# A change to a kernel

A Trainium2 kernel in raw Bass. Each change is traced through the code before it is run; then its result is given, and at the end why.

## The inputs

From the reference program:

~~~python
D_MODEL = 2048
BATCH = 1
SEQ = 256
DEPTH = 1
MEM_LEN = 256
GRID_W = 64
N_MIXERS = 4
GROUP_W = D_MODEL // N_MIXERS
ML_HEADS = 4
ML_DH = GROUP_W // ML_HEADS
ML_CHUNK = 64
ML_CONV = 3
HG_HEADS = 4
HG_DK = GROUP_W // HG_HEADS
HG_CHUNK = 16
FN_GROUPS = 4
FN_CH = GROUP_W // FN_GROUPS
NA_HEADS = 8
NA_DH = GROUP_W // NA_HEADS
NA_KH = 8
NA_KW = 16
XA_HEADS = 4
XA_DH = D_MODEL // XA_HEADS
MOE_GROUPS = 4
MOE_PER_GROUP = 8
MOE_EXPERTS = MOE_GROUPS * MOE_PER_GROUP
MOE_TOPK = 2
MOE_FF = D_MODEL // 4
MOE_BLOCK = 128
EPS = 1e-6
F32 = jnp.float32
IN_SIZES = (GROUP_W, GROUP_W, GROUP_W, GROUP_W, 4 * ML_HEADS,
            GROUP_W, GROUP_W, GROUP_W, GROUP_W, GROUP_W,
            GROUP_W,
            GROUP_W, GROUP_W, GROUP_W)
IN_W = 13 * GROUP_W + 4 * ML_HEADS
kernel_name = 'hybrid_parallel_heads_hmoe_encoder'
_drawn_inputs = setup_inputs
def setup_inputs(seed: int = 0) -> dict:
    key = jax.random.key(seed)
    ks = jax.random.split(key, 24)
    nrm = lambda k, shape, scale: jax.random.normal(k, shape, F32) * scale
    gain = lambda k, shape: 1.0 + 0.02 * jax.random.normal(k, shape, F32)
    gate_base = jnp.tile(jnp.concatenate([jnp.zeros((ML_HEADS,), F32), jnp.linspace(3.0, 6.0, ML_HEADS, dtype=F32)]), 2)
    dsc = D_MODEL ** -0.5
    return {
        'x': nrm(ks[0], (BATCH, SEQ, D_MODEL), 1.0),
        'mem': nrm(ks[1], (BATCH, MEM_LEN, D_MODEL), 1.0),
        'norm_mix': gain(ks[2], (DEPTH, D_MODEL)),
        'norm_cross': gain(ks[3], (DEPTH, D_MODEL)),
        'norm_ffn': gain(ks[4], (DEPTH, D_MODEL)),
        'norm_final': gain(ks[5], (D_MODEL,)),
        'norm_mem': gain(ks[6], (D_MODEL,)),
        'w_in': nrm(ks[7], (DEPTH, D_MODEL, IN_W), dsc),
        'mlstm_conv': nrm(ks[8], (DEPTH, ML_CONV, 2 * GROUP_W), ML_CONV ** -0.5),
        'mlstm_gate_bias': gate_base[None, :] + nrm(ks[9], (DEPTH, 4 * ML_HEADS), 0.1),
        'hgrn_lower_bound': nrm(ks[10], (DEPTH, GROUP_W), 0.1),
        'na_rpb': nrm(ks[11], (DEPTH, NA_HEADS, 2 * NA_KH - 1, 2 * NA_KW - 1), 0.05),
        'group_gain': gain(ks[12], (DEPTH, D_MODEL)),
        'w_out': nrm(ks[13], (DEPTH, D_MODEL, D_MODEL), dsc),
        'xa_wq': nrm(ks[14], (DEPTH, D_MODEL, D_MODEL), dsc),
        'xa_wk': nrm(ks[15], (DEPTH, D_MODEL, D_MODEL), dsc),
        'xa_wv': nrm(ks[16], (DEPTH, D_MODEL, D_MODEL), dsc),
        'xa_wo': nrm(ks[17], (DEPTH, D_MODEL, D_MODEL), dsc),
        'moe_router_group': nrm(ks[18], (DEPTH, D_MODEL, MOE_GROUPS), dsc),
        'moe_router_expert': nrm(ks[19], (DEPTH, D_MODEL, MOE_EXPERTS), dsc),
        'moe_w1': nrm(ks[20], (DEPTH, MOE_EXPERTS, D_MODEL, MOE_FF), dsc),
        'moe_w3': nrm(ks[21], (DEPTH, MOE_EXPERTS, D_MODEL, MOE_FF), dsc),
        'moe_w2': nrm(ks[22], (DEPTH, MOE_EXPERTS, MOE_FF, D_MODEL), MOE_FF ** -0.5),
    }
def setup_inputs(seed=0):
    import zlib
    import numpy as np
    out = dict(_drawn_inputs(seed))
    spreads = {}
    factors = {'norm_cross': 8.0, 'norm_final': 7.543, 'norm_mem': 8.0, 'na_rpb': 2.695, 'norm_ffn': 8.0}
    for name, (base, spread) in spreads.items():
        noise = np.random.default_rng([zlib.crc32(name.encode()), seed]).standard_normal(out[name].shape)
        drawn = base * np.exp(spread * noise) if base else spread * noise
        out[name] = jnp.asarray(drawn.astype(out[name].dtype))
    for name, factor in factors.items():
        out[name] = (out[name] * factor).astype(out[name].dtype)
    return out
~~~

## The kernel

This version passes the check below. Parts that the changes do not touch are left out, as marked.

~~~python
from contextlib import ExitStack
import numpy as np
import concourse.bass as bass
from concourse import mybir
ALU = mybir.AluOpType
ACT = mybir.ActivationFunctionType
AX = mybir.AxisListType
F32 = mybir.dt.float32
I32 = mybir.dt.int32
U32 = mybir.dt.uint32
U8 = mybir.dt.uint8
P = 128
D = 2048
KT = D // P
T = 256
NT = T // P
GW = 512
NH = 4
CH = 4
NCH = KT // CH
RING_A = 4
FF = 512
NE = 32
NG = 4
PG = NE // NG
ECH = 12
EB = 64
OVK = (T - EB) // EB
OVB = (2 * T) // (EB + 1)
SLOTS = 2 * T
EPS = 1e-6
GRID_W = 64
NA_H = 8
NA_D = 64
NA_KW = 16
RPB_R, RPB_C = 15, 31
XA_H = 4
XA_D = D // XA_H
NEG = -1.0e30
LOWEST = -3.0e38
W_IN = [
    ("mq", True, 0, 1.0), ("mk", True, 512, 1.0), ("mv", False, 1024, 1.0), ("mo", False, 1536, 1.0),
    ("hq", True, 2064, 1.0), ("hff", True, 2576, 1.0), ("hfb", True, 3088, 1.0), ("hi", False, 3600, 1.0),
    ("hg", False, 4112, 1.0), ("fu", True, 4624, 1.0), ("nq", True, 5136, NA_D ** -0.5), ("nk", True, 5648, 1.0),
    ("nv", False, 6160, 1.0),
]
G_COL = 2048
G_IN = len(W_IN)
G_WK, G_WV, G_WO, G_WQ, G_XO = G_IN, G_IN + 4, G_IN + 8, G_IN + 12, G_IN + 16
HG_LEVELS = 8
def constants():
    c = np.arange(P)
    ang = 2 * np.pi * np.outer(c, c) / P
    s = np.arange(T)
    angs = 2 * np.pi * np.outer(s, s) / T
    norm = 1.0 / np.sqrt(T * P)
    tok = lambda m: m.reshape(NT, P, T).transpose(1, 0, 2).reshape(P, NT * T)
    dft = np.concatenate([np.cos(ang), np.sin(ang), tok(np.cos(angs) * norm), tok(-np.sin(angs) * norm)], 1)
    flip = np.eye(P)[::-1]
    fwd = np.where(c[:, None] <= c[None, :], 0.0, NEG)
    bwd = np.where(c[:, None] >= c[None, :], 0.0, NEG)
    selh = np.zeros((P, NH, P))
    for h in range(NH):
        selh[h, h] = 1.0
    col = np.arange(GRID_W)
    start = np.clip(col - NA_KW // 2, 0, GRID_W - NA_KW)
    ok = (col[None] >= start[:, None]) & (col[None] < start[:, None] + NA_KW)
    win = np.tile(np.where(ok, 0.0, NEG), (NT, 1))
    mix = np.concatenate([flip, fwd, bwd, selh.reshape(P, -1), win], 1)
    masks = np.zeros((P, 2, HG_LEVELS - 1, P), np.float32)
    for lev in range(HG_LEVELS - 1):
        h = 1 << lev
# ... lines 73 to 76 left out
    before = (c[:, None] < c[None, :]) * 1.0
    route = np.concatenate([before, np.ones((P, P)), np.tile(np.arange(SLOTS), (P, 1)), c[:, None] * 1.0], 1)
# ... lines 79 to 81 left out
class Arena:
    def __init__(self, tensor):
        self.t = tensor
    def __call__(self, kib, *shape, parts=P):
        a = int(round(kib * 256))
        n = int(np.prod(shape))
        v = self.t[0:parts, a:a + n]
        if len(shape) == 2:
            v = v.rearrange("p (a b) -> p a b", b=shape[1])
        if len(shape) == 3:
            v = v.rearrange("p (a b c) -> p a b c", b=shape[1], c=shape[2])
        if len(shape) == 4:
            v = v.rearrange("p (a b c d) -> p a b c d", b=shape[1], c=shape[2], d=shape[3])
        return v
def flat(v):
    if len(v.shape) == 3:
        return v.rearrange("p a b -> p (a b)")
    return v.rearrange("p a b c -> p (a b c)")
def bc_mid(v, n):
    return v.unsqueeze(1).to_broadcast([v.shape[0], n, v.shape[1]])
def bc_last(v, n):
    return v.unsqueeze(2).to_broadcast([v.shape[0], v.shape[1], n])
def program(nc, ins, out, dbg=None):
    dbg = dbg or {}
    with ExitStack() as ctx:
        def sb(name, shape, dt=F32):
            return ctx.enter_context(nc.sbuf_tensor(name, shape, dt))
        def sem(name):
            return ctx.enter_context(nc.semaphore(name))
        arena = Arena(sb("arena", [P, 200 * 256]))
        ident = sb("ident", [P, P])
        cols = sb("cols", [P, 104])
        table = sb("table", [1, 128], I32)
        diag = sb("diag", [P, NT, P])
        st = sb("stats", [P, 64])
        hmask = sb("hmask", [P, 2 * (HG_LEVELS - 1) * P], U8).rearrange("p (d l t) -> p d l t", d=2, t=P)
        ps = ctx.enter_context(nc.psum_tensor("ps", [P, 8, 512], F32))
        h = arena(0, NT, D)
# ... lines 120 to 128 left out
        buf["mv"] = arena(136, NT, NH, P + 1)
        o = 140.25
        for n in ("mo", "hq", "hff", "hfb", "hi", "hg", "fu", "nq", "nk", "nv"):
            a_form = n in ("mo", "hi", "hg", "nv")
            buf[n] = arena(o, NT, GW) if a_form else arena(o, NH, T)
            o += 4
        buf["mq"], buf["mk"] = arena(112, NH, T), arena(116, NH, T)
        decay_to = arena(180.25, NT, NH, T)
        hmask_f = arena(180.25, 2 * (HG_LEVELS - 1) * P)
        dft_c = arena(188.25, 2 * P)
        dft_t = arena(189.25, 2, NT, T)
        mixc = arena(193.25, 7 * P + GRID_W)
        flipm, tri = mixc[:, 0:P], [mixc[:, P:2 * P], mixc[:, 2 * P:3 * P]]
        selh = mixc[0:NH, 3 * P:7 * P].rearrange("p (h t) -> p h t", h=NH)
        win = mixc[:, 7 * P:]
        wg = arena(197, KT, 16)
        rows = arena(198, P)
        gt = arena(120, NH, T, parts=NH)
        gl = arena(124, 2, T, parts=NH)
        lf = arena(126, 2, T, parts=NH)
        gb = arena(96, 2, T, parts=NH)
        gr = arena(98, NH, T, parts=NH)
        gm = arena(102, 2, T, parts=NH)
        gone = arena(104, T)
        gtok = arena(105, NT, 16)
        gbias = st[0:NH, 56:60]
        mlc = arena(106, NT, 4, NH)
        mw = [arena(107, 3, P), arena(108.5, 3, P)]
        msw = [arena(110, 3, P), arena(120, 3, P)]
        marg = [arena(122, T), arena(123, T)]
        mt_ = arena(121.5, P)
        fa = arena(112, NT, NH, 2, P)
        hb = [arena(48, NH, T), arena(52, NH, T)]
        hqk = [arena(56, NH, T), arena(60, NH, T)]
        he = [arena(112, NH, T), arena(116, NH, T)]
        htmp = arena(120, NH, T)
        hone = arena(124, T)
        nbias = [arena(144.25, 2, T), arena(146.25, 2, T)]
        ns, npr, npt = arena(148.25, 2, T), arena(150.25, 2, T), arena(152.25, 2, NT, P)
        qT = arena(80, KT, T)
        oT = memT
        xp, xpt = arena(128, NT, T), arena(130, NT, T)
        xsT = arena(16, KT, SLOTS + EB)
        ysT = arena(52, KT, SLOTS + EB)
        xe = arena(88, KT, EB)
        selgT = arena(96, SLOTS // P, T)
        sg, hT = arena(100, FF // P, EB), arena(101, FF // P, EB)
        sel_r, sel_g, sel_t = arena(64, NT, SLOTS), arena(68, NT, SLOTS), arena(78, SLOTS)
        wr = arena(96, KT, 36)
        rt = arena(72, 1024)
        routec = arena(80, 2 * P + SLOTS + 1)
        before, ones, iota, iotap = (routec[:, 0:P], routec[:, P:2 * P], routec[:, 2 * P:2 * P + SLOTS],
                                     routec[:, 2 * P + SLOTS:])
        r_at = [0]
        def small(*shape):
            a = r_at[0]
            r_at[0] += int(np.prod(shape))
            assert r_at[0] <= 1024
            vv = rt[:, a:r_at[0]]
            return vv.rearrange("p (a b) -> p a b", b=shape[1]) if len(shape) == 2 else vv
        logit, lgrp, gmax8, fine, fmax8 = small(NT, 36), small(NT, 8), small(NT, 8), small(NT, 8), small(NT, 8)
        gidx8, fidx8 = small(NT, 8).bitcast(U32), small(NT, 8).bitcast(U32)
        hit0, hit1, hit, rank = small(NT, NE), small(NT, NE), small(NT, NE), small(3, NE)
        hits, n_first, n_over, st_first, st_over, st_gap, blocks, blk_in, rtmp = [small(NE) for _ in range(9)]
        ftmp = small(NT, 8)
        egrp, gsum, ggate, vdif, w0, w1, e0, e1, slot0, slot1, negm, goh = [small(NT) for _ in range(12)]
        goh4 = small(NT, 4)
        eid, ost, gexp = small(1), small(1), small(4)
        slot_kib = [136 + 8 * i for i in range(8)] + [104 + 8 * i for i in range(4)]
        ering = [arena(k, CH, 512) for k in slot_kib]
        ys = arena(16, SLOTS // P, D)
        fgain = arena(136, D)
        res = arena(144, NT, D)
        def bank(b, *shape):
            w = int(np.prod(shape))
            vv = ps[:, b, 0:w]
            if len(shape) == 2:
                return vv.rearrange("p (a b) -> p a b", b=shape[1])
            if len(shape) == 3:
                return vv.rearrange("p (a b c) -> p a b c", b=shape[1], c=shape[2])
            return vv
        S = {}
        for n in ["x_in", "mem_in", "eye_in", "rows_in", "cmix_in", "cdft_in", "cmask_in", "wg_in", "gbias_in",
                  "bias_in0", "bias_in1", "route_in", "wr_in", "fgain_in", "out_done",
                  "chunk_used", "proj_pe", "proj_a", "proj_b", "act_step", "dve_step", "pool_step",
                  "sq_act", "var_dve", "rs_act", "diag_dve", "tp_pe", "tp_act", "tp_dve", "cols_pe", "cols_act",
                  "conv_dve", "silu_act", "gate_pe", "gate_dve", "gate_act", "ml_pe_s", "ml_pe_m", "ml_arg",
                  "ml_w", "ml_sw", "ml_pv", "ml_den", "ml_y", "fn_pe", "fn_act", "fn_dve",
                  "hp_act", "hp_dve", "h_sub", "h_exp", "h_mulq", "h_mulk", "h_pe", "h_cp", "h_o", "h_oev",
                  "na_s", "na_m", "na_max", "na_p", "na_r", "na_t", "na_tev", "na_o", "na_y", "y_done", "y_act",
                  "xs_pe", "xs_max", "xs_p", "xs_diag", "xs_t", "xs_tev", "xs_o", "xs_oa", "xs_od",
                  "r_pe", "r_dve", "r_act", "g_pe", "g_act", "g_dve", "sg_pe", "sg_act", "tab_dve",
                  "e_used", "e_x", "e_w1", "e_w3", "e_sg", "e_h", "e_w2a", "e_w2", "e_ya", "e_yd",
                  "c_tp", "c_act", "c_dve", "c_pe", "c_add", "fin_dve"]:
            S[n] = sem(n)
        s_ring = [sem(f"ring_a{i}") for i in range(RING_A)]
        s_er = [sem(f"ering{i}") for i in range(ECH)]
        block = ctx.enter_context(nc.Block())
        w_src = {G_WK: "xa_wk", G_WV: "xa_wv", G_WO: "w_out", G_WQ: "xa_wq", G_XO: "xa_wo"}
        g1, g3, g2 = ins["moe_w1"][0], ins["moe_w3"][0], ins["moe_w2"][0]
        def dense_chunk(g, i):
            if g < G_IN:
                w, c0 = ins["w_in"][0], W_IN[g][2]
            else:
                base = G_IN + 4 * ((g - G_IN) // 4)
                w, c0 = ins[w_src[base]][0], 512 * (g - base)
            return w[i * CH * P:(i + 1) * CH * P, c0:c0 + 512].rearrange("(c p) n -> p c n", p=P)
        def expert_chunk(e, i):
            w = (g1, g3, g2)[i // 4]
            w = w[e] if isinstance(e, int) else w[bass.ds(e, 1)].rearrange("a k n -> (a k) n")
            q = i % 4
            if i < 8:
                return w[q * CH * P:(q + 1) * CH * P, :].rearrange("(c p) n -> p c n", p=P)
            return w[:, q * 512:(q + 1) * 512].rearrange("(c p) n -> p c n", p=P)
        @block.sync
        def _(sp):
            sp.dma_start(ident[:], ins["c_eye"]).then_inc(S["eye_in"], 16)
            for n, name in enumerate(["norm_mix", "norm_cross", "norm_ffn", "norm_mem", "group_gain"]):
                src = ins[name] if name == "norm_mem" else ins[name][0]
# ... lines 248 to 251 left out
            def load_dense(g):
                for i in range(NCH):
                    c = g * NCH + i
                    if c >= RING_A:
                        sp.wait_ge(S["chunk_used"], c - RING_A + 1)
                    sp.dma_start(ring_a[i], dense_chunk(g, i)).then_inc(s_ring[i], 16)
# ... lines 258 to 269 left out
            for i in range(8):
                sp.dma_start(ering[i], expert_chunk(0, i)).then_inc(s_er[i], 16)
            for g in range(G_WO, G_XO + 4):
                load_dense(g)
            sp.wait_ge(S["xs_o"], XA_H)
            for i in range(8, ECH):
                sp.dma_start(ering[i], expert_chunk(0, i)).then_inc(s_er[i], 16)
            with nc.allow_non_contiguous_dma(reason="router columns"):
                sp.dma_start(wr[:, :, 0:NG], ins["moe_router_group"][0].rearrange("(c p) n -> p c n", p=P)).then_inc(S["wr_in"], 16)
                sp.dma_start(wr[:, :, NG:], ins["moe_router_expert"][0].rearrange("(c p) n -> p c n", p=P)).then_inc(S["wr_in"], 16)
            sp.dma_start(routec, ins["c_route"]).then_inc(S["route_in"], 16)
            with sp.Fori(1, NE) as e:
                for i in range(ECH):
                    sp.wait_ge(S["e_used"], e * ECH + (i + 1 - ECH))
                    sp.dma_start(ering[i], expert_chunk(e, i)).then_inc(s_er[i], 16)
            sp.wait_ge(S["tab_dve"], 2)
            nov = sp.value_load(table[0:1, 96:97], min_val=0, max_val=OVB)
            with sp.Fori(0, OVB) as b:
                with sp.If(b < nov):
                    e = sp.value_load(table[0:1, bass.ds(b + 32, 1)], min_val=0, max_val=NE - 1)
                    for i in range(ECH):
                        sp.wait_ge(S["e_used"], b * ECH + (NE * ECH + i + 1 - ECH))
                        sp.dma_start(ering[i], expert_chunk(e, i)).then_inc(s_er[i], 16)
            sp.wait_ge(S["c_tp"], 1)
            sp.dma_start(fgain, ins["norm_final"].rearrange("(a d) -> a d", a=1).to_broadcast([P, D])).then_inc(S["fgain_in"], 16)
            for j in range(NT):
# ... lines 296 to 299 left out
        def _(pool):
# ... lines 301 to 312 left out
            for m in range(NA_H // 2 * NT):
# ... lines 314 to 320 left out
                for g in range(2):
                    r = 2 * j + 1 - g
                    for u in range(2):
                        hd = 2 * i + u
                        src = bass.AP(tensor=rpb.tensor, offset=rpb.offset + hd * RPB_R * RPB_C + (7 - r) * RPB_C - 48,
                                      ap=[[1, GRID_W], [RPB_C, 4], [1, GRID_W]])
                        pool.dma_start(nbias[m % 2][g * 64:(g + 1) * 64, u, :].rearrange("p (a w) -> p a w", w=GRID_W),
# ... lines 328 to 331 left out
            def tokens_of(n, s):
                nc.gpsimd.tensor_copy(xe, xsT[:, :, bass.ds(s, EB)]).then_inc(S["e_x"], 1)
            s0 = pool.value_load(table[0:1, 0:1], min_val=0, max_val=SLOTS)
            tokens_of(0, s0)
            with pool.Fori(1, NE) as e:
                s = pool.value_load(table[0:1, bass.ds(e, 1)], min_val=0, max_val=SLOTS)
                pool.wait_ge(S["e_used"], e * ECH - 4)
                tokens_of(e, s)
            nov = pool.value_load(table[0:1, 96:97], min_val=0, max_val=OVB)
            with pool.Fori(0, OVB) as b:
                with pool.If(b < nov):
                    s = pool.value_load(table[0:1, bass.ds(b + 64, 1)], min_val=0, max_val=SLOTS)
                    pool.wait_ge(S["e_used"], b * ECH + (NE * ECH - 4))
                    tokens_of(b, s)
        @block.tensor
        def _(pe):
            mm = nc.tensor.matmul
            def turn(n, src, scales):
                for kk in range(KT // 2):
                    q = n * (KT // 2) + kk
                    if q >= 4:
                        pe.wait_ge(S["tp_act" if q % 2 == 0 else "tp_dve"], (q - 4) // 2 + 1)
                    o_ = bank(4 + kk % 4, 2, NT, P)
                    for u in range(2):
                        for j in range(NT):
                            k = 2 * kk + u
                            last = mm(o_[:, u, j, :], src[:, j, k * P:(k + 1) * P], scales[j], start=True, stop=True)
                    last.then_inc(S["tp_pe"], 1)
# ... lines 360 to 379 left out
            pe.wait_ge(S["rows_in"], 16 * 6)
            mm(ps[:, 0, 0:104], rows[0:104, :], ident[0:104, 0:104], start=True, stop=True).then_inc(S["cols_pe"], 1)
            pe.wait_ge(S["x_in"], 16)
            pe.wait_ge(S["diag_dve"], 1)
# ... lines 384 to 390 left out
            for g, (name, fm, _, _) in enumerate(W_IN):
                dense(g, fm, xT)
                if g == 3:
# ... lines 394 to 400 left out
                    for kind in range(4):
                        for j in range(NT):
                            last = mm(ps[0:NH, 5 + kind // 2, (kind % 2) * T + j * P:(kind % 2) * T + (j + 1) * P],
                                      gtok[:, j, kind * NH:(kind + 1) * NH], ident[:], start=True, stop=True)
                    last.then_inc(S["gate_pe"], 1)
            pe.wait_ge(S["gate_dve"], 3)
            pe.wait_ge(S["gate_act"], 2)
            for j in range(NT):
                for kind in range(4):
                    last = mm(bank(4, NT, 4, NH)[:, j, kind, :], gr[:, kind, j * P:(j + 1) * P], ident[0:NH, 0:NH],
                              start=True, stop=True)
            last.then_inc(S["gate_pe"], 1)
# ... lines 413 to 492 left out
            for m in range(NA_H // 2 * NT):
# ... lines 494 to 509 left out
                for u in range(2):
                    for s in range(NT):
                        last = mm(bank(5, 2, NT, P)[:, u, s, :], npr[:, u, s * P:(s + 1) * P], ident[:], start=True, stop=True)
                last.then_inc(S["na_t"], 1)
                pe.wait_ge(S["na_tev"], m + 1)
# ... lines 515 to 521 left out
            pe.wait_ge(S["y_done"], 4)
            turn(2, y, [ident[:]] * 2)
            pe.wait_ge(S["tp_act"], 12)
            pe.wait_ge(S["tp_dve"], 12)
# ... lines 526 to 535 left out
            def xa_scores(hd):
                if hd >= 1:
                    pe.wait_ge(S["xs_p"], 2 * hd)
                for j in range(NT):
                    for c in range(NH):
                        last = mm(bank(4, NT, T)[:, j, :], qT[:, 4 * hd + c, j * P:(j + 1) * P], kT[:, 4 * hd + c, :],
                                  start=(c == 0), stop=(c == NH - 1))
                last.then_inc(S["xs_pe"], 1)
# ... lines 544 to 570 left out
            for j in range(NT):
                for k_ in range(KT):
                    last = mm(bank(4, NT, 36)[:, j, :], xT[:, k_, j * P:(j + 1) * P], wr[:, k_, :], start=(k_ == 0), stop=(k_ == KT - 1))
            last.then_inc(S["r_pe"], 1)
            pe.wait_ge(S["route_in"], 16)
            pe.wait_ge(S["r_dve"], 3)
            o_ = bank(5, 3, NE)
            mm(o_[:, 0, :], before, hit[:, 0, :], start=True, stop=True)
            mm(o_[:, 1, :], before, hit[:, 1, :], start=True, stop=False)
            mm(o_[:, 1, :], ones, hit[:, 0, :], start=False, stop=True)
            mm(o_[:, 2, :], ones, hits, start=True, stop=True).then_inc(S["r_pe"], 1)
            pe.wait_ge(S["r_dve"], 4)
            mm(ps[0:1, 6, 0:P], eid, ident[:], start=True, stop=True)
            mm(ps[0:1, 6, P:2 * P], ost, ident[:], start=True, stop=True).then_inc(S["r_pe"], 1)
            pe.wait_ge(S["tab_dve"], 1)
            for k_ in range(KT):
                if k_ >= 4:
                    pe.wait_ge(S["g_act" if k_ % 2 == 0 else "g_dve"], (k_ - 4) // 2 + 1)
                elif k_ == 2:
                    pe.wait_ge(S["tab_dve"], 2)
                for j in range(NT):
                    last = mm(ps[:, 4 + k_ % 4, :], h[:, j, k_ * P:(k_ + 1) * P], sel_r[:, j, :], start=(j == 0), stop=(j == NT - 1))
                last.then_inc(S["g_pe"], 1)
            pe.wait_ge(S["g_act"], KT // 2)
            pe.wait_ge(S["g_dve"], KT // 2 + 1)
            for s in range(SLOTS // P):
                for j in range(NT):
                    last = mm(bank(4 + s // 2, 2, NT, P)[:, s % 2, j, :], sel_g[:, j, s * P:(s + 1) * P], ident[:], start=True, stop=True)
            last.then_inc(S["sg_pe"], 1)
            def expert(n):
                pe.wait_ge(S["e_x"], n + 1)
                for half in range(2):
                    for i in range(4):
                        pe.wait_ge(s_er[4 * half + i], (n + 1) * 16)
                        for c in range(CH):
                            for f in range(FF // P):
                                first = i == 0 and c == 0 and f == 0
                                last = mm(bank(half, FF // P, EB)[:, f, :], ering[4 * half + i][:, c, f * P:(f + 1) * P],
                                          xe[:, i * CH + c, :], start=first, stop=(i == 3 and c == CH - 1), skip_group_check=True)
                        last.then_inc(S["e_used"], 1)
                pe.wait_ge(S["e_h"], n + 1)
                for i in range(4):
                    pe.wait_ge(s_er[8 + i], (n + 1) * 16)
                    if i == 0:
                        pe.wait_ge(S["e_ya"], n + 1)
                    if i == 2:
                        pe.wait_ge(S["e_yd"], n + 1)
                    for c in range(4):
                        for f in range(FF // P):
                            last = mm(bank(2 + i // 2, 8, EB)[:, (i % 2) * 4 + c, :], ering[8 + i][:, f, c * P:(c + 1) * P],
                                      hT[:, f, :], start=(f == 0), stop=(f == FF // P - 1))
                    last.then_inc(S["e_used"], 1)
            pe.wait_ge(S["sg_act"], 1)
            pe.wait_ge(S["proj_b"], G_XO + 4)
            with pe.Fori(0, NE) as e:
                expert(e)
            pe.wait_ge(S["tab_dve"], 2)
            nov = pe.value_load(table[0:1, 96:97], min_val=0, max_val=OVB)
            with pe.Fori(0, OVB) as b:
                with pe.If(b < nov):
                    expert(b + NE)
            nc.tensor.matmul(ps[:, 4, 0:P], ident[:], ident[:], start=True, stop=True).then_inc(S["c_tp"], 1)
            pe.wait_ge(S["c_act"], 1)
            pe.wait_ge(S["c_dve"], 1)
            n = 0
            for s in range(SLOTS // P):
                for kk in range(4):
                    if n >= 4:
                        pe.wait_ge(S["c_act" if n % 2 == 0 else "c_dve"], (n - 4) // 2 + 2)
                    for u in range(4):
                        k_ = 4 * kk + u
                        last = mm(ps[:, 4 + n % 4, u * P:(u + 1) * P], ysT[:, k_, s * P:(s + 1) * P], ident[:], start=True, stop=True)
                    last.then_inc(S["c_tp"], 1)
                    n += 1
            pe.wait_ge(S["c_act"], 9)
            pe.wait_ge(S["c_dve"], 9)
            for j in range(NT):
                for g in range(4):
                    m = 4 * j + g
                    if m >= 4:
                        pe.wait_ge(S["c_add"], m - 3)
                    for s in range(SLOTS // P):
                        last = mm(ps[:, m % 4, :], selgT[:, s, j * P:(j + 1) * P], ys[:, s, g * 512:(g + 1) * 512],
                                  start=(s == 0), stop=(s == SLOTS // P - 1))
                    last.then_inc(S["c_pe"], 1)
        @block.scalar
        def _(act):
            fn = nc.scalar.activation
            steps, calls = [0], [0]
            def step(ins_):
                steps[0] += 1
                ins_.then_inc(S["act_step"], 1)
                act.wait_ge(S["act_step"], steps[0])
            def squares(src):
                step(fn(flat(ps[:, 0:4, :]), src[:, 0, :], ACT.Square, accum_out=st[:, 0:1]))
                fn(flat(ps[:, 0:4, :]), src[:, 1, :], ACT.Square, accum_out=st[:, 1:2]).then_inc(S["sq_act"], 1)
            def rsqrt(w):
                calls[0] += 1
                act.wait_ge(S["var_dve"], calls[0])
                step(fn(st[:, 16:16 + w], st[:, 8:8 + w], ACT.Ln))
                fn(st[:, 24:24 + w], st[:, 16:16 + w], ACT.Exp, scale=-0.5).then_inc(S["rs_act"], 1)
            def turned(n, dst, gain):
                for kk in range(0, KT // 2, 2):
                    act.wait_ge(S["tp_pe"], n * (KT // 2) + kk + 1)
                    for u in range(2):
                        k = 2 * kk + u
                        last = fn(dst[:, k, :], ps[:, 4 + kk % 4, u * T:(u + 1) * T], ACT.Copy, scale=cols[:, gain * KT + k:gain * KT + k + 1])
                    last.then_inc(S["tp_act"], 1)
            def dense_out(g, dst, scale=1.0):
                act.wait_ge(S["chunk_used"], NCH * (g + 1))
                fn(dst, ps[:, 2 * (g % 2), :] if len(dst.shape) == 2 else bank(2 * (g % 2), NH, P), ACT.Copy, scale=scale).then_inc(S["proj_a"], 1)
            act.wait_ge(S["cols_pe"], 1)
            fn(cols[:], ps[:, 0, 0:104], ACT.Copy).then_inc(S["cols_act"], 1)
            act.wait_ge(S["cols_act"], 1)
            act.wait_ge(S["x_in"], 16)
# ... lines 686 to 693 left out
            for g, (name, fm, _, scale) in enumerate(W_IN):
# ... lines 695 to 701 left out
                if g == 2:
                    act.wait_ge(S["conv_dve"], 1)
                    fn(flat(buf["q"]), flat(buf["q"]), ACT.Silu).then_inc(S["silu_act"], 1)
                    act.wait_ge(S["conv_dve"], 2)
                    fn(flat(buf["k"]), flat(buf["k"]), ACT.Silu).then_inc(S["silu_act"], 1)
                if g in (3, 4, 8):
                    b_ = buf[name]
                    act.wait_ge(S["proj_a"], g + 1)
                    act.wait_ge(S["proj_b"], g + 1)
                    fn(flat(b_), flat(b_), ACT.Sigmoid if g == 3 else ACT.Silu).then_inc(S["silu_act"], 1)
                if g == 5:
                    act.wait_ge(S["gate_dve"], 2)
# ... lines 714 to 736 left out
            act.wait_ge(S["fn_pe"], 1)
            fn(fa[:, 0].rearrange("p g c n -> p (g c n)"), flat(ps[:, 4:6, :]), ACT.Copy).then_inc(S["fn_act"], 1)
            act.wait_ge(S["fn_pe"], 2)
            fn(y[:, 0, 2 * GW:3 * GW], ps[:, 4, :], ACT.Copy).then_inc(S["fn_act"], 1)
            rsqrt(NT)
            for w, name in enumerate(("hff", "hfb")):
# ... lines 743 to 759 left out
            act.wait_ge(S["h_o"], 1)
            fn(y[:, 0, GW:2 * GW], ps[:, 4, :], ACT.Copy).then_inc(S["h_oev"], 1)
            rsqrt(NT * NH)
            rsqrt(NT)
            for m in range(NA_H // 2 * NT):
# ... lines 765 to 771 left out
                if m >= 1:
                    act.wait_ge(S["na_o"], m)
                fn(npt.rearrange("p u s t -> p (u s t)"), ps[:, 5, :], ACT.Copy).then_inc(S["na_tev"], 1)
                if m % 2 == 1:
                    g = G_WV + m // 2
                    dense_out(g, v[:, 0, GW * (m // 2):GW * (m // 2 + 1)])
            rsqrt(NT)
            turned(2, memT, 4)
            act.wait_ge(S["proj_a"], G_WO + 4)
            act.wait_ge(S["proj_b"], G_WO + 4)
            squares(h)
            rsqrt(NT)
            turned(3, xT, 1)
            for g in range(G_WQ, G_WQ + 4):
                n = 4 * (g - G_WQ)
                dense_out(g, flat(qT[:, n:n + 2, :]))
            for hd in range(XA_H):
                act.wait_ge(S["xs_max"], hd + 1)
                if hd >= 1:
                    act.wait_ge(S["xs_t"], hd)
                for j in range(NT):
                    fn(xp[:, j, :], bank(4, NT, T)[:, j, :], ACT.Exp, bias=st[:, 52 + j:53 + j], scale=XA_D ** -0.5,
                       accum_out=st[:, 54 + j:55 + j]).then_inc(S["xs_p"], 1)
                act.wait_ge(S["xs_t"], hd + 1)
                if hd >= 1:
                    act.wait_ge(S["xs_o"], hd)
                fn(flat(xpt), ps[:, 5, :], ACT.Copy).then_inc(S["xs_tev"], 1)
                act.wait_ge(S["xs_o"], hd + 1)
                fn(flat(oT[:, 4 * hd:4 * hd + 2, :]), ps[:, 6, :], ACT.Copy).then_inc(S["xs_oa"], 1)
            act.wait_ge(S["proj_a"], G_XO + 4)
            act.wait_ge(S["proj_b"], G_XO + 4)
            squares(h)
            rsqrt(NT)
            turned(4, xT, 2)
            act.wait_ge(S["r_dve"], 1)
            for j in range(NT):
                step(fn(gexp, logit[:, j, 0:NG], ACT.Exp, bias=negm[:, j:j + 1], accum_out=gsum[:, j:j + 1]))
            act.wait_ge(S["r_dve"], 2)
            fn(vdif, vdif, ACT.Exp).then_inc(S["r_act"], 1)
            for k in range(0, KT, 2):
                act.wait_ge(S["g_pe"], k + 1)
                fn(xsT[:, k, 0:SLOTS], ps[:, 4 + k % 4, :], ACT.Copy, scale=cols[:, 2 * KT + k:2 * KT + k + 1]).then_inc(S["g_act"], 1)
            act.wait_ge(S["sg_pe"], 1)
            fn(flat(selgT), flat(ps[:, 4:6, :]), ACT.Copy).then_inc(S["sg_act"], 1)
            act.wait_ge(S["sg_act"], 1)
            act.wait_ge(S["tab_dve"], 2)
            fn(sg[:, 0, 0:1], selgT[:, 0, 0:1], ACT.Copy).then_inc(S["e_ya"], 1)
            def expert(n, s):
                act.wait_ge(S["e_used"], n * ECH + 4)
                fn(flat(sg), ps[:, 0, 0:FF // P * EB], ACT.Silu).then_inc(S["e_sg"], 1)
                act.wait_ge(S["e_used"], n * ECH + 10)
                act.wait_ge(S["e_ya"], n + 1)
                fn(ysT[:, 0:8, bass.ds(s, EB)], bank(2, 8, EB), ACT.Copy).then_inc(S["e_ya"], 1)
            act.wait_ge(S["e_ya"], 1)
            with act.Fori(0, NE) as e:
                s = act.value_load(table[0:1, bass.ds(e, 1)], min_val=0, max_val=SLOTS)
                expert(e, s)
            nov = act.value_load(table[0:1, 96:97], min_val=0, max_val=OVB)
            with act.Fori(0, OVB) as b:
                with act.If(b < nov):
                    s = act.value_load(table[0:1, bass.ds(b + 64, 1)], min_val=0, max_val=SLOTS)
                    expert(b + NE, s)
            act.wait_ge(S["c_tp"], 1)
            fn(sg[:, 0, 0:1], selgT[:, 0, 0:1], ACT.Copy).then_inc(S["c_act"], 1)
            n = 0
            for s in range(SLOTS // P):
                for kk in range(4):
                    if n % 2 == 0:
                        act.wait_ge(S["c_tp"], n + 2)
                        fn(ys[:, s, kk * 512:(kk + 1) * 512], ps[:, 4 + n % 4, :], ACT.Copy).then_inc(S["c_act"], 1)
                    n += 1
            act.wait_ge(S["c_add"], 8)
            squares(h)
            rsqrt(NT)
        @block.vector
        def _(dve):
            V = nc.vector
            steps, calls, norms = [0], [0], [0]
            def step(ins_):
                steps[0] += 1
                ins_.then_inc(S["dve_step"], 1)
                dve.wait_ge(S["dve_step"], steps[0])
            def rsqrt(w, inv):
                calls[0] += 1
                ss, var, r, t_ = st[:, 0:w], st[:, 8:8 + w], st[:, 24:24 + w], st[:, 32:32 + w]
                V.tensor_scalar(var, ss, inv, EPS, ALU.mult, ALU.add).then_inc(S["var_dve"], 1)
                dve.wait_ge(S["rs_act"], calls[0])
                step(V.tensor_tensor(t_, r, r, ALU.mult))
                step(V.tensor_tensor(t_, t_, var, ALU.mult))
                step(V.tensor_scalar(t_, t_, -0.5, 1.5, ALU.mult, ALU.add))
                step(V.tensor_tensor(r, r, t_, ALU.mult))
            def row_scale():
                norms[0] += 1
                dve.wait_ge(S["sq_act"], norms[0])
                rsqrt(NT, 1.0 / D)
                for j in range(NT):
                    last = V.tensor_scalar(diag[:, j, :], ident[:], st[:, 24 + j:25 + j], None, ALU.mult)
                last.then_inc(S["diag_dve"], 1)
            def turned(n, dst, gain):
                for kk in range(1, KT // 2, 2):
                    dve.wait_ge(S["tp_pe"], n * (KT // 2) + kk + 1)
                    for u in range(2):
                        k = 2 * kk + u
                        last = V.tensor_scalar(dst[:, k, :], ps[:, 4 + kk % 4, u * T:(u + 1) * T],
                                               cols[:, gain * KT + k:gain * KT + k + 1], None, ALU.mult)
                    last.then_inc(S["tp_dve"], 1)
            def dense_out(g, dst, scale=1.0):
                dve.wait_ge(S["chunk_used"], NCH * (g + 1))
                src = ps[:, 2 * (g % 2) + 1, :] if len(dst.shape) == 2 else bank(2 * (g % 2) + 1, NH, P)
                (V.tensor_copy(dst, src) if scale == 1.0 else V.tensor_scalar(dst, src, scale, None, ALU.mult)).then_inc(S["proj_b"], 1)
            def dense_add(g, n):
                dve.wait_ge(S["chunk_used"], NCH * (g + 1))
                for j in range(NT):
                    hv = h[:, j, GW * n:GW * (n + 1)]
                    V.tensor_tensor(hv, ps[:, 2 * (g % 2) + j, :], hv, ALU.add).then_inc(S["proj_a" if j == 0 else "proj_b"], 1)
            def group_norm(m):
                yv = y[:, :, GW * m:GW * (m + 1)]
                gtmp = arena(128, NT, GW)
                step(V.tensor_tensor(gtmp, yv, yv, ALU.mult))
                step(V.tensor_reduce(st[:, 0:NT], gtmp, AX.X, ALU.add))
                rsqrt(NT, 1.0 / GW)
                for j in range(NT):
                    last = V.tensor_scalar(yv[:, j, :], yv[:, j, :], st[:, 24 + j:25 + j], None, ALU.mult)
                last.then_inc(S["y_done"], 1)
# ... lines 896 to 1011 left out
            def halves(x, half):
                vv = flat(x).rearrange("p (b u t) -> p b u t", u=2, t=half)
                return vv[:, :, 0, :], vv[:, :, 1, :]
# ... lines 1015 to 1027 left out
            def queries(s):
                w, half = s // HG_LEVELS, 1 << (s % HG_LEVELS)
                dve.wait_ge(S["h_exp"], s + 1)
                if s >= 1:
                    dve.wait_ge(S["h_pe"], s)
                u = 1 if w == 0 else 0
                V.tensor_tensor(halves(hqk[s % 2], half)[u], halves(he[s % 2], half)[u], halves(buf["hq"], half)[u],
                                ALU.mult).then_inc(S["h_mulq"], 1)
            def scores(s):
                w, lev = s // HG_LEVELS, s % HG_LEVELS
                dve.wait_ge(S["h_pe"], s + 2)
                dve.wait_ge(S["h_cp"], s + 1)
                b0 = 6 - 2 * (s % 2)
                if lev == HG_LEVELS - 1:
                    o_ = decay_to[:, w, :, P:2 * P] if w == 0 else decay_to[:, w, :, 0:P]
                    V.tensor_copy(o_, bank(b0, NH, P)).then_inc(S["h_cp"], 1)
                else:
                    for u in range(NT):
                        last = V.copy_predicated(decay_to[:, u, :, u * P:(u + 1) * P], bc_mid(hmask[:, w, lev, :], NH), bank(b0 + u, NH, P))
                    last.then_inc(S["h_cp"], 1)
# ... lines 1048 to 1111 left out
            for hd in range(XA_H):
# ... lines 1113 to 1121 left out
                for j in range(NT):
                    last = V.tensor_scalar(diag[:, j, :], ident[:], st[:, 44 + j:45 + j], None, ALU.mult)
                last.then_inc(S["xs_diag"], 1)
                dve.wait_ge(S["xs_o"], hd + 1)
# ... lines 1126 to 1181 left out
            one32 = ones[:, 0:NE]
            step(V.tensor_scalar(n_first, count, float(EB), None, ALU.min))
            V.tensor_tensor(n_over, count, n_first, ALU.subtract)
            step(V.tensor_tensor_scan(st_first, one32, n_first, 0.0, ALU.mult, ALU.add))
            step(V.tensor_tensor_scan(st_over, one32, n_over, st_first[:, NE - 1:NE], ALU.mult, ALU.add))
            V.tensor_tensor(st_first, st_first, n_first, ALU.subtract)
            step(V.tensor_tensor(st_over, st_over, n_over, ALU.subtract))
            step(V.scalar_tensor_tensor(st_gap, st_over, float(-EB), st_first, ALU.add, ALU.subtract))
            step(V.tensor_scalar(blocks, n_over, 0.0, None, ALU.is_gt))
            for k in range(1, OVK):
                step(V.tensor_scalar(rtmp, n_over, float(k * EB), None, ALU.is_gt))
                step(V.tensor_tensor(blocks, blocks, rtmp, ALU.add))
            step(V.tensor_tensor_scan(blk_in, one32, blocks, 0.0, ALU.mult, ALU.add))
            step(V.tensor_scalar(rtmp, blk_in, iotap, None, ALU.is_le))
            step(V.tensor_reduce(eid, rtmp, AX.X, ALU.add))
            step(V.tensor_scalar(eid, eid, float(NE - 1), None, ALU.min))
            step(V.tensor_tensor(blocks, blk_in, blocks, ALU.subtract))
            step(V.scalar_tensor_tensor(blocks, blocks, float(-EB), st_over, ALU.mult, ALU.add))
            step(V.tensor_scalar(rtmp, iota[:, 0:NE], eid, None, ALU.is_equal))
            step(V.tensor_tensor(rtmp, rtmp, blocks, ALU.mult))
            step(V.tensor_reduce(ost, rtmp, AX.X, ALU.add))
            step(V.scalar_tensor_tensor(ost, iotap, float(EB), ost, ALU.mult, ALU.add))
            V.tensor_scalar(ost, ost, float(SLOTS), None, ALU.min).then_inc(S["r_dve"], 1)
            for j in range(NT):
                rj = rank[:, j, :]
                step(V.scalar_tensor_tensor(rtmp, rj, float(EB), st_gap, ALU.is_ge, ALU.mult))
                step(V.tensor_tensor(rtmp, rtmp, rj, ALU.add))
                step(V.tensor_tensor(rj, rtmp, st_first, ALU.add))
            slot = rank[:, 0:NT, :]
            step(V.tensor_tensor(hit0, hit0, slot, ALU.mult))
            step(V.tensor_reduce(slot0, hit0, AX.X, ALU.add))
            step(V.tensor_tensor(hit1, hit1, slot, ALU.mult))
            step(V.tensor_reduce(slot1, hit1, AX.X, ALU.add))
            for j in range(NT):
                for sel, a0, a1 in ((sel_r, st[:, 40 + j:41 + j], st[:, 40 + j:41 + j]), (sel_g, w0[:, j:j + 1], w1[:, j:j + 1])):
                    V.tensor_scalar(sel[:, j, :], iota, slot0[:, j:j + 1], a0, ALU.is_equal, ALU.mult)
                    step(V.tensor_scalar(sel_t, iota, slot1[:, j:j + 1], a1, ALU.is_equal, ALU.mult))
                    last = V.tensor_tensor(sel[:, j, :], sel[:, j, :], sel_t, ALU.add)
                    if not (j == 1 and sel is sel_g):
                        step(last)
            last.then_inc(S["tab_dve"], 1)
            dve.wait_ge(S["r_pe"], 3)
            V.tensor_copy(table[0:1, 0:NE], st_first[0:1, :])
            V.tensor_copy(table[0:1, 32:64], ps[0:1, 6, 0:32])
            V.tensor_copy(table[0:1, 64:96], ps[0:1, 6, P:P + 32])
            V.tensor_copy(table[0:1, 96:97], blk_in[0:1, NE - 1:NE]).then_inc(S["tab_dve"], 1)
            for k in range(1, KT, 2):
                dve.wait_ge(S["g_pe"], k + 1)
                V.tensor_scalar(xsT[:, k, 0:SLOTS], ps[:, 4 + k % 4, :], cols[:, 2 * KT + k:2 * KT + k + 1], None, ALU.mult).then_inc(S["g_dve"], 1)
            V.memset(xsT[:, :, SLOTS:], 0.0).then_inc(S["g_dve"], 1)
            dve.wait_ge(S["sg_act"], 1)
            V.tensor_copy(hT[:, 0, 0:1], ident[:, 0:1]).then_inc(S["e_yd"], 1)
            dve.wait_ge(S["tab_dve"], 2)
            def expert(n, s):
                dve.wait_ge(S["e_used"], n * ECH + 8)
                dve.wait_ge(S["e_sg"], n + 1)
                V.tensor_tensor(flat(hT), ps[:, 1, 0:FF // P * EB], flat(sg), ALU.mult).then_inc(S["e_h"], 1)
                dve.wait_ge(S["e_used"], n * ECH + 12)
                dve.wait_ge(S["e_yd"], n + 1)
                V.tensor_copy(ysT[:, 8:16, bass.ds(s, EB)], bank(3, 8, EB)).then_inc(S["e_yd"], 1)
            dve.wait_ge(S["e_yd"], 1)
            with dve.Fori(0, NE) as e:
                s = dve.value_load(table[0:1, bass.ds(e, 1)], min_val=0, max_val=SLOTS)
                expert(e, s)
            nov = dve.value_load(table[0:1, 96:97], min_val=0, max_val=OVB)
            with dve.Fori(0, OVB) as b:
                with dve.If(b < nov):
                    s = dve.value_load(table[0:1, bass.ds(b + 64, 1)], min_val=0, max_val=SLOTS)
                    expert(b + NE, s)
            dve.wait_ge(S["c_tp"], 1)
            V.tensor_copy(hT[:, 0, 0:1], ident[:, 0:1]).then_inc(S["c_dve"], 1)
            n = 0
            for s in range(SLOTS // P):
                for kk in range(4):
                    if n % 2 == 1:
                        dve.wait_ge(S["c_tp"], n + 2)
                        V.tensor_copy(ys[:, s, kk * 512:(kk + 1) * 512], ps[:, 4 + n % 4, :]).then_inc(S["c_dve"], 1)
                    n += 1
            for j in range(NT):
                for g in range(4):
                    m = 4 * j + g
                    hv = h[:, j, g * 512:(g + 1) * 512]
                    dve.wait_ge(S["c_pe"], m + 1)
                    V.tensor_tensor(hv, ps[:, m % 4, :], hv, ALU.add).then_inc(S["c_add"], 1)
            norms[0] += 1
            dve.wait_ge(S["sq_act"], norms[0])
            rsqrt(NT, 1.0 / D)
            dve.wait_ge(S["fgain_in"], 16)
            for j in range(NT):
                V.scalar_tensor_tensor(res[:, j, :], h[:, j, :], st[:, 24 + j:25 + j], fgain, ALU.mult, ALU.mult).then_inc(S["fin_dve"], 1)
INS = ["x", "mem", "norm_mix", "norm_cross", "norm_ffn", "norm_final", "norm_mem", "w_in", "mlstm_conv", "mlstm_gate_bias",
       "na_rpb", "group_gain", "w_out", "xa_wq", "xa_wk", "xa_wv", "xa_wo", "moe_router_group", "moe_router_expert",
       "moe_w1", "moe_w3", "moe_w2"]
def kernel(**inputs):
    import numpy as _np
    import concourse.bacc as _bacc
    from concourse import mybir as _mybir
    from concourse.bass_utils import run_bass_kernel_spmd as _run
    nc = _bacc.Bacc("TRN2", target_bir_lowering=False, num_devices=1)
    arrays, aps = {}, {}
    given = {n: inputs[n] for n in INS}
    given.update(constants())
    for name, a in given.items():
        a = _np.ascontiguousarray(a)
        arrays[f"in_{name}_dram"] = a
        aps[name] = nc.dram_tensor(f"in_{name}_dram", a.shape, _mybir.dt.from_np(a.dtype), kind="ExternalInput").ap()
    out = nc.dram_tensor("out_0_dram", (1, T, D), _mybir.dt.float32, kind="ExternalOutput").ap()
# ... lines 1289 to 1292 left out
~~~

## The check

Each version is built for the chip and then run in the instruction-level simulator with its race detector on. The run must end, and the outputs must be finite and agree with the reference within bounds. A version can fail by a data race, a semaphore race, a deadlock, NaN or inf, wrong values, a read of memory that it has not written, or a refusal by the build. The simulator fills memory that was never written with NaN and refuses most reads of bytes that still belong to an earlier tile.

## Change 1, to the kernel above

~~~diff
--- before.py
+++ after.py
@@ -24,9 +24,9 @@
 NG = 4
 PG = NE // NG
 ECH = 12
-EB = 64
-OVK = (T - EB) // EB
-OVB = (2 * T) // (EB + 1)
+EB = 96
+OVK = -(-(T - EB) // EB)
+OVB = 2 * T // EB
 SLOTS = 2 * T
 EPS = 1e-6
 GRID_W = 64
@@ -169,12 +169,12 @@
         oT = memT
         xp, xpt = arena(128, NT, T), arena(130, NT, T)
         xsT = arena(16, KT, SLOTS + EB)
-        ysT = arena(52, KT, SLOTS + EB)
-        xe = arena(88, KT, EB)
-        selgT = arena(96, SLOTS // P, T)
-        sg, hT = arena(100, FF // P, EB), arena(101, FF // P, EB)
+        ysT = arena(54, KT, SLOTS + EB)
+        xe = arena(92, KT, EB)
+        selgT = arena(98, SLOTS // P, T)
+        sg, hT = sb("sg", [P, FF // P, EB]), sb("hT", [P, FF // P, EB])
         sel_r, sel_g, sel_t = arena(64, NT, SLOTS), arena(68, NT, SLOTS), arena(78, SLOTS)
-        wr = arena(96, KT, 36)
+        wr = arena(101, KT, 36)
         rt = arena(72, 1024)
         routec = arena(80, 2 * P + SLOTS + 1)
         before, ones, iota, iotap = (routec[:, 0:P], routec[:, P:2 * P], routec[:, 2 * P:2 * P + SLOTS],
@@ -613,11 +613,11 @@
                     pe.wait_ge(s_er[8 + i], (n + 1) * 16)
                     if i == 0:
                         pe.wait_ge(S["e_ya"], n + 1)
-                    if i == 2:
+                    if i == 1:
                         pe.wait_ge(S["e_yd"], n + 1)
                     for c in range(4):
                         for f in range(FF // P):
-                            last = mm(bank(2 + i // 2, 8, EB)[:, (i % 2) * 4 + c, :], ering[8 + i][:, f, c * P:(c + 1) * P],
+                            last = mm(bank(2 + i, 4, EB)[:, c, :], ering[8 + i][:, f, c * P:(c + 1) * P],
                                       hT[:, f, :], start=(f == 0), stop=(f == FF // P - 1))
                     last.then_inc(S["e_used"], 1)
             pe.wait_ge(S["sg_act"], 1)
@@ -629,7 +629,7 @@
             with pe.Fori(0, OVB) as b:
                 with pe.If(b < nov):
                     expert(b + NE)
-            nc.tensor.matmul(ps[:, 4, 0:P], ident[:], ident[:], start=True, stop=True).then_inc(S["c_tp"], 1)
+            nc.tensor.matmul(ps[:, 6, 0:P], ident[:], ident[:], start=True, stop=True).then_inc(S["c_tp"], 1)
             pe.wait_ge(S["c_act"], 1)
             pe.wait_ge(S["c_dve"], 1)
             n = 0
@@ -818,10 +818,12 @@
             fn(sg[:, 0, 0:1], selgT[:, 0, 0:1], ACT.Copy).then_inc(S["e_ya"], 1)
             def expert(n, s):
                 act.wait_ge(S["e_used"], n * ECH + 4)
-                fn(flat(sg), ps[:, 0, 0:FF // P * EB], ACT.Silu).then_inc(S["e_sg"], 1)
-                act.wait_ge(S["e_used"], n * ECH + 10)
+                fn(flat(sg[:]), ps[:, 0, 0:FF // P * EB], ACT.Silu).then_inc(S["e_sg"], 1)
+                act.wait_ge(S["e_used"], n * ECH + 9)
                 act.wait_ge(S["e_ya"], n + 1)
-                fn(ysT[:, 0:8, bass.ds(s, EB)], bank(2, 8, EB), ACT.Copy).then_inc(S["e_ya"], 1)
+                fn(ysT[:, 0:4, bass.ds(s, EB)], bank(2, 4, EB), ACT.Copy)
+                act.wait_ge(S["e_used"], n * ECH + 11)
+                fn(ysT[:, 8:12, bass.ds(s, EB)], bank(4, 4, EB), ACT.Copy).then_inc(S["e_ya"], 1)
             act.wait_ge(S["e_ya"], 1)
             with act.Fori(0, NE) as e:
                 s = act.value_load(table[0:1, bass.ds(e, 1)], min_val=0, max_val=SLOTS)
@@ -1235,10 +1237,12 @@
             def expert(n, s):
                 dve.wait_ge(S["e_used"], n * ECH + 8)
                 dve.wait_ge(S["e_sg"], n + 1)
-                V.tensor_tensor(flat(hT), ps[:, 1, 0:FF // P * EB], flat(sg), ALU.mult).then_inc(S["e_h"], 1)
+                V.tensor_tensor(flat(hT[:]), ps[:, 1, 0:FF // P * EB], flat(sg[:]), ALU.mult).then_inc(S["e_h"], 1)
+                dve.wait_ge(S["e_used"], n * ECH + 10)
+                dve.wait_ge(S["e_yd"], n + 1)
+                V.tensor_copy(ysT[:, 4:8, bass.ds(s, EB)], bank(3, 4, EB))
                 dve.wait_ge(S["e_used"], n * ECH + 12)
-                dve.wait_ge(S["e_yd"], n + 1)
-                V.tensor_copy(ysT[:, 8:16, bass.ds(s, EB)], bank(3, 8, EB)).then_inc(S["e_yd"], 1)
+                V.tensor_copy(ysT[:, 12:16, bass.ds(s, EB)], bank(5, 4, EB)).then_inc(S["e_yd"], 1)
             dve.wait_ge(S["e_yd"], 1)
             with dve.Fori(0, NE) as e:
                 s = dve.value_load(table[0:1, bass.ds(e, 1)], min_val=0, max_val=SLOTS)
~~~

### Trace

1. The hunks in order.
 - Constants: EB 64→96, OVK 3→2 (ceil(160/96)), OVB 7→5 (512//96).
 - Arena: xsT 16..54 KiB (16·608·4 = 38 KiB), ysT 54..92, xe 92..98, selgT 98..102, wr 101..103.25. `sg` and `hT` become separate SBUF tensors of 1536 B per partition.
 - PE w2: output goes to `bank(2 + i, 4, EB)`, so banks 2..5; the `e_yd` wait moves from i=2 to i=1.
 - PE dummy matmul: bank 4→6.
 - ACT expert: waits at e_used +4, +9, +11; copies banks 2 and 4 to ysT rows 0:4 and 8:12.
 - DVE expert: waits at +8, +10, +12; copies banks 3 and 5 to rows 4:8 and 12:16.

2. Does SBUF still hold everything? Bytes per partition: arena 204800, ident 512, cols 416, table 512, diag 1024, stats 256, hmask 1792 give 209312. Adding 3072 gives 212384. The Trainium skill's SBUF page gives 224 KiB less 16 KiB of DMA scratch, about 208 KiB = 212992. That leaves 608 bytes. The printed allocations fit, narrowly; small builder constants would have to exceed 608 bytes to break this. The lines left out after `h = arena(0, NT, D)` are not counted.

3. Are there enough overflow blocks? A token picks an expert at most once, so count ≤ 256 and n_over ≤ 160. `for k in range(1, OVK)` runs k=1 only: blocks = (n_over>0) + (n_over>96), at most 2, and ceil(160/96)=2. For the total, one block costs at least 97 slots and two cost at least 193. From 512 slots, 97·5=485 gives 5, and 193+193+97=483 gives 5. Six would need at least 3·193=579. OVB=5 is enough, despite the changed formula.

4. Do slots and windows agree? `st_gap = st_over - EB - st_first`, applied at rank ≥ 96, makes slot = st_over + rank − 96. A block starts at st_over + 96·(b − blocks before), through `float(-EB)` and `iotap*EB`. The largest start is 512 by `ALU.min`, so the window ends at 608, the width of xsT and ysT. Experts write ascending windows; a tail that spills past n_first is overwritten by the next expert or overflow block. All 512 slots are covered.

5. Do PSUM shapes fit? `bank(half, 4, 96)` is 384 fp32, 1536 B of a 2048 B bank. The old `bank(2, 8, EB)` would need 768 at EB=96, and the split removes that. For w1/w3 only the first matmul has start; it clears the bank's bits and each other f column range overwrites on first touch, disjoint columns as before. In w2 the groups of c are complete one after another, so clearing earlier bits loses nothing.

6. Row mapping. Chunk i holds w2 columns 512i.., i.e. k rows 4i..4i+3. Bank 2→0:4, bank 3→4:8, bank 4→8:12, bank 5→12:16. All four quarters agree.

7. Semaphore values, n=0: w1/w3 take e_used to 8 and i=0..3 to 9, 10, 11, 12. ACT reads bank 2 at ≥9 and bank 4 at ≥11; DVE reads bank 3 at ≥10 and bank 5 at ≥12. For n=17 the base is 204, giving 213, 215, 214, 216. For the last overflow expert, n=36 at most, base 432 behaves alike. Only PE increments e_used.

8. Can PE overwrite a bank still being read? At expert n+1, i=0 waits e_ya ≥ n+2, whose increment sits on the bank 4 copy, behind the bank 2 copy. The PSUM page of the Trainium skill states that ScalarE and VectorE queues are strict FIFO, so the bank 2 copy precedes it. i=1 waits e_yd ≥ n+2 the same way for banks 3 and 5. i=2 and i=3 follow those waits on PE. The moved wait is placed before bank 3's first matmul. Concurrent readers are on different banks: ACT 2/4, DVE 3/5.

9. Could the uncounted first copies leave a write race on ysT? Next expert's first copy waits `e_ya` (or `e_yd`) ≥ n+1, incremented by the later copy of the previous expert on the same engine. The two engines own disjoint rows. The scan sequence uses the same form: `n_over` is written without an increment and read after the following step; the FIFO queue is what supports it.

10. Deadlock? PE i=0 needs only the previous expert's e_ya; ACT reaches that at e_used +11 and DVE at +12 of the previous expert, both already issued. No cycle. Pool's `e * ECH - 4` still means eight chunks of the previous expert, the last read of xe.

11. sg and hT. DVE reads sg before e_h, and PE waits e_h before w2, so ACT's next Silu at (n+1)·12+4 comes later. hT is rewritten at (n+1)·12+8, after PE's w2 of n. `flat(sg[:])` gives an AP; `hT[:, f, :]` indexes the handle, legally.

12. Banks 4 and 5 entering and leaving. Before expert 0 they hold the selgT transposes; PE waits `sg_act` 1, after ACT's copy. On leaving, bank 4 or 5 may still be read when the dummy is issued, but it now writes bank 6, whose readers ended at the g_act/g_dve waits. The transposes into bank 4 wait c_act and c_dve ≥ 1, from dummy copies queued behind each engine's last expert copy. Closed.

13. Overlaps from the moves. wr and selgT share 101..102: selgT is written after `sg_pe`, while the router matmuls precede it in PE order. wr ends at 103.25, below ering[8] at 104. xe does not touch wr. ysT covers sel_r, sel_g, rt and routec; its first write needs e_used ≥ 9, after sg and both tab_dve increments. xsT's new 52..54 is written after g_pe, so after PE's router reads of xT. ys 16..48 stays clear of ysT at 54.

14. Is 101..103.25 free when wr is loaded after `xs_o`? The base buffers are left out. 96..98.25 and 104 upward were filled at that same point. A 16 KiB buffer cannot lie in the 5.75 KiB between without touching one of them. Only a small unseen buffer could object. qT at 80..96 is dead before xe is written; Pool's opening waits are left out.

15. Nothing printed fails. The riskiest new access is PE's write of bank 3 at i=1 against DVE's old copy, closed by `if i == 1: pe.wait_ge(S["e_yd"], n + 1)`; next is the bank 6 dummy. The residual doubt is the 608-byte SBUF margin and the left-out layout. The forecast is a pass.

Verdict before the run: it passes the check (chance of passing: 87 in 100).

### Result

The version passed the check.

## Why change 1 passed

A near version failed with a data race:

~~~text
PsumBankConflict: PSUM bank conflict (core 0): PE WRITE(ps) and the earlier Activation READ(ps) both use PSUM bank 4, partitions 0-31, and nothing orders them: the earlier instruction is Activation instruction #309 and engine PE is only synchronized with Activation instructions through #307.
Prior Instruction I-4453 : ACT Activation out=[dt.float32@arena_set:R[Activation_tmp_4451][[51200, 128], [608, 4], [1, 96]]] in=[dt.float32@ps_set+2048:[[4096, 128], [1, 384]], 0, 1, 0] func=ActivationFunctionType.Copy  update:S[e_ya]++1
[cut]
~~~

From that version to this one:

~~~diff
--- before.py
+++ after.py
@@ -630,5 +630,5 @@
                 with pe.If(b < nov):
                     expert(b + NE)
-            nc.tensor.matmul(ps[:, 4, 0:P], ident[:], ident[:], start=True, stop=True).then_inc(S["c_tp"], 1)
+            nc.tensor.matmul(ps[:, 6, 0:P], ident[:], ident[:], start=True, stop=True).then_inc(S["c_tp"], 1)
             pe.wait_ge(S["c_act"], 1)
             pe.wait_ge(S["c_dve"], 1)
~~~

Widening `EB` to 96 makes one quarter of w2's output 4 × 96 = 384 fp32, so it takes one bank, and `bank(2 + i, 4, EB)` spreads the four quarters over banks 2 to 5. Before the change w2 used banks 2 and 3 only, so a dummy matmul into bank 4 met no reader.

After it, ACT's last expert copy reads `bank(4, 4, EB)`, and PE waits on nothing for that copy before the dummy. The near version left the dummy at `ps[:, 4, 0:P]`. Its message names the pair: PE's write and the Activation read at `ps_set+2048` (4 × 512 fp32, bank 4), with PE synchronized only through #307 while the read is #309.

Writing `ps[:, 6, 0:P]` removes the pair. Bank 6's ACT reads ended before `pe.wait_ge(S["g_act"], KT // 2)`, and DVE's table copies before `tab_dve` reached 2. The transposes that reuse banks 4 and 5 wait for `c_act` and `c_dve`, whose increments stand behind the last expert copies.

The rule is in the message and in the Trainium skill's PSUM page: two engines on one bank and quadrant must be ordered. Inside the loop, `e_ya` at i=0 and `e_yd` at i=1 supply that order.

The trace in hindsight. Step 12 decided it: bank 4 or 5 "may still be read when the dummy is issued, but it now writes bank 6". The near version's message shows exactly that hazard on bank 4. Step 15 ranked bank 3 first and this dummy second; removing the bank 3 wait was not run.

The recount of 212384 bytes, the 608 left, five blocks and e_used 213 to 216 agrees.

Steps 13 and 14 rested partly on left-out layout, and step 14 inferred a free 98.25 to 104 KiB from buffer sizes. The pass settles for the checker the SBUF fit and that layout; it settles nothing about the chip.

To carry over. When a change spreads a loop's output over more PSUM banks, check every later write to the newly used banks, including dummy matmuls that only signal, for a wait on the loop's last reads.
